# A change to a kernel

A Trainium2 kernel in raw Bass. Each change is traced through the code before it is run; then its result is given, and at the end why.

## The inputs

From the reference program:

~~~python
D_MODEL = 1024
BATCH = 1
SEQ = 1024
DEPTH = 1
CHUNK = 64
CONV_DIM = 512
CONV_WIDTH = 31
SB_HEADS = 8
SB_HEAD_DIM = 64
SB_DIM = SB_HEADS * SB_HEAD_DIM
Q_BLOCK = 128
N_BRANCH = 2
PEER_HEADS = 8
PEER_KEY_DIM = 256
PEER_HALF = PEER_KEY_DIM // 2
N_KEYS = 128
N_EXPERTS = N_KEYS * N_KEYS
PEER_TOPK = 16
TOKEN_BLOCK = 128
LN_EPS = 1e-5
DEEPNORM_ALPHA = (2.0 * DEPTH) ** 0.25
DEEPNORM_BETA = (8.0 * DEPTH) ** -0.25
COL_CONV = 0
COL_Q = COL_CONV + 2 * CONV_DIM
COL_K = COL_Q + SB_DIM
COL_V = COL_K + SB_DIM
COL_GATE = COL_V + SB_DIM
IN_COLS = COL_GATE + N_BRANCH * D_MODEL
kernel_name = "hybrid_conv_stickbreak_peer_deepnorm"
_drawn_inputs = setup_inputs
def setup_inputs(seed: int = 0) -> dict:
    key = jax.random.key(seed)
    ks = jax.random.split(key, 24)
    L, D = DEPTH, D_MODEL
    f32 = jnp.float32
    nrm = lambda k, shape, s: jax.random.normal(k, shape, f32) * s
    x = jax.random.normal(ks[0], (BATCH, SEQ, D), f32)
    w_in = nrm(ks[1], (L, D, IN_COLS), D ** -0.5)
    col_scale = jnp.ones((IN_COLS,), f32).at[COL_V:COL_GATE].set(DEEPNORM_BETA)
    w_in = w_in * col_scale
    b_in = nrm(ks[2], (L, IN_COLS), 0.02)
    conv_w_dw = nrm(ks[3], (L, CONV_WIDTH, CONV_DIM), CONV_WIDTH ** -0.5)
    conv_b_dw = nrm(ks[4], (L, CONV_DIM), 0.02)
    conv_ln_g = 1.0 + nrm(ks[5], (L, CONV_DIM), 0.02)
    conv_ln_b = nrm(ks[6], (L, CONV_DIM), 0.02)
    conv_w_pw2 = nrm(ks[7], (L, CONV_DIM, D), DEEPNORM_BETA * CONV_DIM ** -0.5)
    conv_b_pw2 = nrm(ks[8], (L, D), 0.02)
    sb_w_o = nrm(ks[9], (L, SB_DIM, D), DEEPNORM_BETA * SB_DIM ** -0.5)
    w_out = nrm(ks[10], (L, D, D), DEEPNORM_BETA * D ** -0.5)
    b_out = nrm(ks[11], (L, D), 0.02)
    ln1_g = 1.0 + nrm(ks[12], (L, D), 0.02)
    ln1_b = nrm(ks[13], (L, D), 0.02)
    peer_w_q = nrm(ks[14], (L, D, PEER_HEADS * PEER_KEY_DIM), D ** -0.5)
    peer_keys_1 = nrm(ks[15], (L, PEER_HEADS, N_KEYS, PEER_HALF), PEER_HALF ** -0.5)
    peer_keys_2 = nrm(ks[16], (L, PEER_HEADS, N_KEYS, PEER_HALF), PEER_HALF ** -0.5)
    peer_u = nrm(ks[17], (L, N_EXPERTS, D), D ** -0.5)
    peer_v = nrm(ks[18], (L, N_EXPERTS, D), DEEPNORM_BETA)
    ln2_g = 1.0 + nrm(ks[19], (L, D), 0.02)
    ln2_b = nrm(ks[20], (L, D), 0.02)
    return {"x": x, "w_in": w_in, "b_in": b_in,
            "conv_w_dw": conv_w_dw, "conv_b_dw": conv_b_dw,
            "conv_ln_g": conv_ln_g, "conv_ln_b": conv_ln_b,
            "conv_w_pw2": conv_w_pw2, "conv_b_pw2": conv_b_pw2,
            "sb_w_o": sb_w_o, "w_out": w_out, "b_out": b_out,
            "ln1_g": ln1_g, "ln1_b": ln1_b,
            "peer_w_q": peer_w_q, "peer_keys_1": peer_keys_1, "peer_keys_2": peer_keys_2,
            "peer_u": peer_u, "peer_v": peer_v,
            "ln2_g": ln2_g, "ln2_b": ln2_b}
def setup_inputs(seed=0):
    import zlib
    import numpy as np
    out = dict(_drawn_inputs(seed))
    spreads = {}
    factors = {'b_in': 3.204,
     'conv_b_dw': 3.484,
     'conv_ln_g': 4.199,
     'conv_ln_b': 4.323,
     'conv_b_pw2': 2.834,
     'ln2_g': 2.836,
     'ln2_b': 2.949}
    for name, (base, spread) in spreads.items():
        noise = np.random.default_rng([zlib.crc32(name.encode()), seed]).standard_normal(out[name].shape)
        drawn = base * np.exp(spread * noise) if base else spread * noise
        out[name] = __import__('jax').numpy.asarray(drawn.astype(out[name].dtype))
    for name, factor in factors.items():
        out[name] = (out[name] * factor).astype(out[name].dtype)
    return out
~~~

## The kernel

This version passes the check below. Parts that the changes do not touch are left out, as marked.

~~~python
import math
from contextlib import ExitStack
import concourse.bass as bass
from concourse import mybir
F32 = mybir.dt.float32
F32R = mybir.dt.float32r
BF16 = mybir.dt.bfloat16
U32 = mybir.dt.uint32
ALU = mybir.AluOpType
ACT = mybir.ActivationFunctionType
AX_X = mybir.AxisListType.X
P = 128
# ... lines 13 to 20 left out
PAD = TAPS - 1
HEADS = 8
DH = 64
PAIRS = HEADS // 2
PH = 8
NKEY = 128
# ... lines 27 to 33 left out
QUAD = 32
# ... lines 35 to 43 left out
    def __init__(self, eng, sem, base=0, started=None):
        self.eng, self.sem, self.base, self.n, self.started = eng, sem, base, 0, started
# ... lines 46 to 54 left out
        self.sem, self.spent = sem, spent
def wait_again(eng, again, value):
    eng.wait_ge(again.sem, again.spent + value)
# ... lines 58 to 64 left out
DENSE = 2
GB = NB - DENSE
TURNS = GB * PH
STEPS = TOPK // 2
# ... lines 69 to 84 left out
def stick_step(u):
    G = ATT0 + u // BLK * sum(STICK_STEPS) + sum(STICK_STEPS[:u % BLK])
# ... lines 87 to 119 left out
TAIL = 3
V_STEPS = 31
U_STEPS = TURNS * STEPS - U0 - V_STEPS - TAIL
PICK0 = 32 * STEPS
PICK_PARTS = 4
NT = NKEY
CH = 8
GROUPS = DENSE * P // 4
GT = 32
NGT = DENSE * P // GT
USLOTS = 6
VSLOTS = 6
AHEAD = 2
HALF_CH = CH // 2
NQ = NT // HALF_CH
G_STEP0 = PICK0 + DENSE * PH * PICK_PARTS - U0
G_STEPS = 24
KEPT = 2
def g_first(o):
    return GROUPS * o // G_STEPS
def g_full(i):
    return G_STEP0 + next(o for o in range(1, G_STEPS + 1) if g_first(o) >= GROUPS // NGT * (i + 1))
def v_chunk(c):
    return (c - KEPT) % (NT // CH)
def v_expert(n):
    return v_chunk(n // CH) * CH + n % CH
def u_first(s):
    return NT * s // U_STEPS
def v_first(v):
    return NT * v // V_STEPS
def w_step(q):
    return U_STEPS + max(v for v in range(V_STEPS) if v_first(v) <= q * HALF_CH)
def place(pb):
    return NB - 1 if pb == GB - 1 else pb
def dense_head(k):
    return (1 + k // DENSE) % PH
def build(nc, xT_d, x_d, w_proj_d, w_v_d, w_mix_d, w_out_d, slabs_d, uv_d, ut_d, cols_d, bv_d,
          b_out_d, ln1_g_d, ln1_b_d, ln2_g_d, ln2_b_d, g_d, act_d, out_d):
    ctx = ExitStack()
    with ctx:
# ... lines 160 to 283 left out
        act_out = [at(8 * i, CH, DENSE * P) for i in range(2)]
        act_q = [at(4 * i, HALF_CH, DENSE * P) for i in range(4)]
        w_lo_q = [w_lo_bytes[:, i * D:(i + 1) * D].rearrange("p (a b) -> p a b", b=DENSE * P) for i in range(4)]
        w_hi_q = [w_hi2_bytes[:, i * D:(i + 1) * D].rearrange("p (a b) -> p a b", b=DENSE * P) for i in range(4)]
        g_in = [at(16 + 8 * i, NGT, CH * GT) for i in range(2)]
        g_out = [[(0, NKEY, at(168, NKEY, GT))],
                 [(0, NKEY // 2, at(48, NKEY // 2, GT)), (NKEY // 2, NKEY, at(64, NKEY // 2, GT))]]
# ... lines 291 to 293 left out
        picks = at(28, DENSE, 3, P)
        picksT = at(25, DENSE, 3, P)
# ... lines 296 to 302 left out
        dense_y = [at(64 + 4 * j, D) for j in range(DENSE)]
# ... lines 304 to 454 left out
        u_in = [Again(xT_in[i], 32 if i < PAIRS else 16) for i in range(USLOTS)]
        u_used = Again(z_done, 32)
        act_ready = Again(rest_done, 32)
        act_stored = [Again(wout_in[i], 16) for i in range(2)]
# ... lines 459 to 466 left out
        g_read = Again(out_read, 4)
        g_stored = [Again(wv_in, 16), Again(bv_in, 16)]
# ... lines 469 to 471 left out
        v_used = Again(branch_done, 8)
        g_loaded = [Again(wconv_in[i], 64) for i in range(2)]
        act_loaded = [Again(u_in[i].sem, u_in[i].spent + 16 * len(range(i, NT, USLOTS))) for i in range(4)]
        w_mul = Again(mix_step, 8)
# ... lines 476 to 503 left out
        def _(sp_eng):
# ... lines 505 to 521 left out
            def load_conv(c, j):
# ... lines 523 to 526 left out
                src = w_proj_d[2 * c + j, :, :].rearrange("p (a b) -> p a b", b=HALF)
                sp_eng.dma_start(kT[:, 2 * j:2 * j + 2, 0:HALF], src).then_inc(wconv_in[j], 16)
# ... lines 529 to 557 left out
            def load_slab_late(i, half):
                _, h = SLABS[i]
                if half == 0:
                    if i > LATE_SLAB:
                        sp_eng.wait_ge(q_psum, 2 * i - 1)
                    cs = slice(0, KD * P)
                else:
                    if i > LATE_SLAB:
                        sp_eng.wait_ge(score_psum, i)
                    cs = slice(KD * P, KD * 2 * P + 2 * NKEY)
# ... lines 568 to 574 left out
            def store_last(half):
                hs = slice(half * HALF, (half + 1) * HALF)
                sp_eng.wait_ge(out_ready, NB + half)
                sp_eng.dma_start(out_d[row_of(GB - 1):row_of(GB - 1) + P, hs], pre2[:, hs]).then_inc(stored, 16)
# ... lines 579 to 582 left out
            def load_part(i):
                if i >= 4:
                    sp_eng.wait_ge(part_done, i - 3)
                if i < 2 * PAIRS:
                    src = w_proj_d[(3 * CC + i) if i < PAIRS else (2 * CC + i - PAIRS), :, :]
                else:
                    k = 2 * (i - 2 * PAIRS)
                    src = w_v_d[:, k:k + 2, :]
                sp_eng.dma_start(w_part[i % 4], src).then_inc(w_in[i % 4], 16)
            def load_xT_late(p):
                sp_eng.wait_ge(z_late, 2 * BLK * (p + 1))
                sp_eng.dma_start(xT_late[:, 2 * p:2 * p + 2, :], xT_d[:, 2 * p:2 * p + 2, 1, :]).then_inc(xT_in[p], 16)
            def load_wout_late(q):
                sp_eng.dma_start(w_out_late[q], w_out_d[:, 2 * q:2 * q + 2, :]).then_inc(w_in[q], 16)
            load_slab(0)
            sp_eng.dma_start(xT_part, xT_d[:, :, 1, :]).then_inc(xT_part_in, 16)
            load_x(1)
            load_slab(1)
            load_slab(2)
            load_x(2)
            load_x(3)
            load_slab(3)
            sp_eng.wait_ge(wout_done, BLK)
            sp_eng.dma_start(ln2_g_bc[0:1, :], ln2_g_d.partition_broadcast(1)).then_inc(rows_in, 16)
            sp_eng.dma_start(ln2_b_bc[0:1, :], ln2_b_d.partition_broadcast(1)).then_inc(rows_in, 16)
            for i in range(4, LATE_SLAB):
                if i - 4 < 2 * (CC - 1):
                    load_conv((i - 2) // 2, 1 - i % 2)
                load_slab(i)
            sp_eng.wait_ge(y_read, 1)
            load_part(0)
            sp_eng.wait_ge(score_psum, LATE_SLAB)
            for i in range(1, 4):
                load_part(i)
            sp_eng.wait_ge(conv_late_done, CC)
            sp_eng.dma_start(bv_bc, bv_d.partition_broadcast(P)).then_inc(bv_late_in, 16)
            store_out(0)
            for i in range(4, PARTS):
                load_part(i)
            load_xT_late(0)
            store_out(1)
            for p in range(1, PAIRS):
                load_xT_late(p)
            last_unit = PAIRS * BLK - 1
            sp_eng.wait_ge(att_late_done, 2 * last_unit + 2)
            sp_eng.wait_ge(turned_late, 4 * last_unit + 2)
            load_w_late(0)
            sp_eng.wait_ge(turned_late, 4 * last_unit + 4)
            sp_eng.wait_ge(y_read, 2)
            load_w_late(1)
            sp_eng.wait_ge(values_late, 2 * last_unit + 2)
            load_wout_late(0)
            load_w_late(2)
            sp_eng.wait_ge(idx_ready, START + 2 * 3 * PH)
            sp_eng.dma_start(x_in[1], x_d[row_of(BLK):row_of(BLK) + P, :]).then_inc(x_loaded, 16)
            sp_eng.dma_start(b_out_bc[1][0:1, :], b_out_d.partition_broadcast(1)).then_inc(rows_in, 16)
            sp_eng.dma_start(ln1_g_bc[1][0:1, :], ln1_g_d.partition_broadcast(1)).then_inc(rows_in, 16)
            sp_eng.dma_start(ln1_b_bc[1][0:1, :], ln1_b_d.partition_broadcast(1)).then_inc(rows_in, 16)
            load_w_late(3)
            load_w_late(4)
            store_out(2)
            load_w_late(5)
            load_w_late(6)
            load_w_late(7)
            sp_eng.wait_ge(branch_late, KD - 1)
            load_wout_late(1)
            sp_eng.wait_ge(gate_late_psum, 2 * KD)
            load_wout_late(2)
            load_wout_late(3)
            load_x(BLK + 1)
            load_x(BLK + 2)
            sp_eng.wait_ge(wout_done, BLK + 3)
            for half in range(2):
                load_slab_late(LATE_SLAB, half)
            load_x(BLK + 3)
            for half in range(2):
                load_slab_late(LATE_SLAB + 1, half)
            def load_u(n):
                if n == 0:
                    sp_eng.wait_ge(score_psum, LATE_SLAB + 1)
                    sp_eng.wait_ge(wout_done, NB)
                if n == USLOTS - 1:
                    sp_eng.wait_ge(y_read, BLK)
# ... lines 666 to 705 stand in the diff
                    s0 = (i - LATE_SLAB - 3) * STEPS
                    if n == (USLOTS - 1 if s0 < 0 else u_first(s0 + 2) + USLOTS):
# ... lines 708 to 733 stand in the diff
                sp_eng.dma_start(out_d[row_of(GB + j):row_of(GB + j) + P, :], dense_y[j]).then_inc(stored, 16)
            for half in range(2):
                store_last(half)
            sp_eng.wait_ge(stored, 16 * (NB + 1))
        @block.gpsimd
        def _(pool):
            for s in psum_read + expert_used + [idx_ready, idx_copied]:
                pool.sem_inc(s, START)
            for j in range(CC):
                pool.memset(conv_in[:, j, HALF:HALF + PAD], 0.0).then_inc(pad_ready, 1)
            pool.memset(mean_w[1], 1.0 / CONV).then_inc(consts, 1)
            pool.memset(ones_row[:, :], 1.0).then_inc(consts, 1)
            pool.memset(two_eyes, 0.0).then_inc(pool_step, 1)
            pool.memset(quad_eye, 0.0).then_inc(pool_step, 1)
            pool.iota(live[:, 0:P].bitcast(mybir.dt.int32), pattern=[[1, P]], base=0, channel_multiplier=0)
            pool.iota(iota_i[:, :], pattern=[[1, TOPK]], base=0, channel_multiplier=0).then_inc(consts, 1)
            def ones_where(tile, n, base):
                return pool.affine_select(out=tile, in_=tile, compare_op=ALU.not_equal, fill=1.0, base=base,
                                          pattern=[[-1, n]], channel_multiplier=1)
            pool.wait_ge(pool_step, 2)
            for r in range(P // QUAD):
                last = ones_where(quad_eye, QUAD, -r * QUAD)
                if r < 3:
                    last.then_inc(pool_step, 1)
                    pool.wait_ge(pool_step, 3 + r)
            last.then_inc(consts, 1)
            ones_where(two_eyes[:, 0:P], P, 0).then_inc(consts, 1)
            ones_where(two_eyes[:, P:2 * P], P, 0).then_inc(consts, 1)
            pool.wait_ge(v_read, BLK)
            pool.memset(starts[:, P:HALF], 0.0).then_inc(starts_ready, 1)
            pool.tensor_copy(starts[:, 0:P], ident).then_inc(starts_ready, 1)
            for k in range(2):
                pool.memset(stick[:, k, 0:1], 0.0).then_inc(stick_zero, 1)
            with pool.Fori(0, TURNS) as t:
                for s in range(TOPK):
                    if s % RING == 0:
                        wait_alone(pool, idx_ready, START + t * 2 + (s // RING + 1), consts)
                        pool.tensor_copy(idx_now[:, s:s + RING],
                                         idx_f[:, s:s + RING]).then_inc(idx_copied, 1)
                        wait_alone(pool, idx_copied, START + t * 2 + (s // RING + 1), consts)
                    wait_alone(pool, expert_used[s % RING], START + t * 2 + s // RING, consts)
                    pool.indirect_dma_start(
                        out=ring[:, s % RING, :], out_offset=None, in_=uv_d,
                        in_offset=bass.IndirectOffsetOnAxis(ap=idx_now[:, s:s + 1], axis=0),
                    ).then_inc(gathered[s % RING], 16)
        @block.tensor
        def _(pe):
            pe.wait_ge(consts, 6)
            with pe.Fori(0, 4) as it:
                for j in range(4):
                    pe.wait_ge(w1_split, it * 4 + j + 1)
                    pe.wait_ge(psum_read[j], START + it)
                    for k in range(KD):
                        if j == 0:
                            pe.wait_ge(x_split, k + 1)
                        last = split_products(ps[:, 2 * j + 1, :], (w1_hi_r[:, j, k, :], w1_lo_r[:, j, k, :]),
                                              (x_hi_r[:, k, :], x_lo_r[:, k, :]), k == 0, k == KD - 1)
                    last.then_inc(proj_done, 1)
            def value_block(b):
                j = b % 4
                if j % 2 == 1:
                    pe.wait_ge(psum_read[j // 2], START + CC)
                for k in range(KD):
                    if b == BLK:
                        pe.wait_ge(wv_split, k + 1)
                    ts = slice(j * P, (j + 1) * P)
                    last = split_products(ps[:, j, :], (x_hi_r[:, k, ts], x_lo_r[:, k, ts]),
                                          (wv_hi_r[:, k, :], wv_lo_r[:, k, :]), k == 0, k == KD - 1)
                last.then_inc(v_done, 1)
            def conv_mean(h, bank):
                for c in range(CC):
                    last = nc.tensor.matmul(ps[:, bank, :], mean_w[h], conv_h[h][:, c, :], start=(c == 0), stop=(c == CC - 1))
                last.then_inc(mean_done, 1)
            def conv_var(h, bank):
                for c in range(CC):
                    pe.wait_ge(squared, CC * (1 - h) + c + 1)
                    last = nc.tensor.matmul(ps[:, bank, :], mean_w[h], conv_sq[h][:, c, :], start=(c == 0), stop=(c == CC - 1))
                last.then_inc(var_done, 1)
            for b in range(BLK, NB):
                value_block(b)
            pe.wait_ge(psum_read[2], START + CC)
            pe.wait_ge(psum_read[3], START + CC)
            def scores_of(n):
# ... lines 817 to 822 left out
                for hd in range(2):
                    r = slice(hd * DH, (hd + 1) * DH)
# ... lines 825 to 839 left out
            def values_of(n):
# ... lines 841 to 848 left out
                for m in range(NB - b):
                    for hd in range(2):
                        r = slice(hd * DH, (hd + 1) * DH)
# ... lines 852 to 856 left out
            def gate_group(n):
# ... lines 858 to 861 left out
                for k in range(KD):
                    ws = slice(g * D + k * P, g * D + (k + 1) * P)
# ... lines 864 to 883 left out
            for m in range(KD):
# ... lines 885 to 887 left out
                for y, hi, lo in ((0, conv_hi_r, conv_lo_r), (1, att_hi_r, att_lo_r)):
                    if m == 0 and y == 1:
                        pe.wait_ge(out_read, PAIRS)
                    for k in range(CC):
                        ws = slice(y * HALF + k * P, y * HALF + (k + 1) * P)
# ... lines 893 to 950 left out
            def first_queries():
# ... lines 952 to 954 left out
                def first_scores(half):
                    hs = slice(half * P, (half + 1) * P)
                    pe.wait_ge(q_ready, half + 1)
                    return nc.tensor.matmul(ps[:, 4 + half, 0:NKEY], qT_block[:, half, :], keys[:, hs], start=True, stop=True)
# ... lines 959 to 1009 left out
            def experts(t, g):
# ... lines 1011 to 1014 left out
                for turn in range(4):
                    s, h = 2 * g + turn // 2, turn % 2
                    cs = slice(D + h * HALF, D + (h + 1) * HALF)
                    for r in range(P // QUAD):
                        out = (r + turn) % 4 * QUAD
                        rows = slice(r * QUAD, (r + 1) * QUAD)
# ... lines 1021 to 1027 left out
            def merge(pb):
                y = y_bank(pb)
                for turn, part in ((1, pre2[:, 0:HALF]), (2, onehot_row), (3, pre2[:, HALF:2 * HALF])):
# ... lines 1031 to 1033 left out
                    for r in range(P // QUAD):
                        src = (r + turn) % 4 * QUAD
                        rows, out = slice(src, src + QUAD), slice(r * QUAD, (r + 1) * QUAD)
                        last = nc.tensor.matmul(ps[out, y + turn % 2, :], quad_eye[rows, :], part[rows, :],
# ... lines 1038 to 1089 left out
            def stick_scores(u, hd):
# ... lines 1091 to 1097 left out
                r = slice(hd * DH, (hd + 1) * DH)
# ... lines 1099 to 1113 left out
            def stick_values(u, hd):
# ... lines 1115 to 1119 left out
                r = slice(hd * DH, (hd + 1) * DH)
# ... lines 1121 to 1150 left out
            def beside(t, g):
                G = t * STEPS + g
                c, odd = divmod(t - 1, 2)
# ... lines 1154 to 1193 left out
                j, o = divmod(G - OUT0, 4)
# ... lines 1195 to 1213 left out
            def turn_picks(j):
                pe.wait_ge(score_ready, len(SLABS))
                wait_again(pe, picked, DENSE * PH)
# ... lines 1217 to 1219 left out
            def u_tile(n):
# ... lines 1221 to 1223 left out
                if n >= 4 and n % 2 == 0:
                    wait_again(pe, act_ready, n // 2 - 1)
                wait_again(pe, u_in[n % USLOTS], 16 * (n // USLOTS + 1))
                o = n % 2 * 2 * P
                for k in range(KD):
                    last = nc.tensor.matmul(ps[:, 5 + n % 4 // 2, o:o + 2 * P], u_slot[n % USLOTS][:, k, :],
                                            x1T[:, BLK - DENSE:BLK, k, :], start=(k == 0), stop=(k == KD - 1),
                                            skip_group_check=True)
                last.then_inc(u_used.sem, 1)
            def g_group(i):
                wait_again(pe, hot_ready, i + 1)
                if i == 0:
                    wait_again(pe, picks_ready, DENSE)
                if i >= 2:
                    wait_again(pe, g_read, i - 1)
# ... lines 1239 to 1242 left out
            def v_tile(n):
                if n == 0:
                    wait_again(pe, act_ready, NT // 2)
                    wait_again(pe, g_read, GROUPS)
                q, i = divmod(n, HALF_CH)
# ... lines 1248 to 1250 left out
                for j in range(DENSE):
                    js = slice(j * P, (j + 1) * P)
                    for h in range(2):
                        hs = slice(h * HALF, (h + 1) * HALF)
                        last = split_products(ps[:, 4 + 2 * j + h, :], (w_hi_q[q % 4][:, i, js], w_lo_q[q % 4][:, i, js]),
                                              (v_hi_r[n % VSLOTS][:, hs], v_lo_r[n % VSLOTS][:, hs]), n == 0, n == NT - 1)
                last.then_inc(v_used.sem, 1)
            def dense(s):
                if s == G_STEP0:
                    for j in range(DENSE):
                        turn_picks(j)
                if 0 <= s < U_STEPS:
                    for n in range(u_first(s), u_first(s + 1)):
# ... lines 1264 to 1268 left out
                v = s - U_STEPS
# ... lines 1270 to 1327 left out
        def _(act):
# ... lines 1329 to 1473 left out
            def score_out(i):
# ... lines 1475 to 1479 left out
                if j0 == 0:
                    r = c * BLK * PH + h
                    act.wait_ge(idx_ready, START + 2 * r)
                    src = ps[:, score_bank(i) if slab_alone(i) else pair_bank(i, 0), 0:2 * NKEY]
                    last = nc.scalar.activation(live, src, ACT.Copy)
# ... lines 1485 to 1569 left out
            def late_sigmoid(m, g):
                act.wait_ge(gate_late_psum, 2 * m + g + 1)
                if m == 0:
                    act.wait_ge(values_late, 2 * BLK * PAIRS)
                else:
                    act.wait_ge(mixed_late, m)
                b = m + C_GA + g * KD
                nc.scalar.activation(gate_late[:, g, :], ps[:, 4 + g, :], ACT.Tanh, bias=half_bias[:, g * KD + m:g * KD + m + 1],
                                     scale=0.5).then_inc(gate_tanh, 1)
                act.wait_ge(gate_tanh, 2 * m + g + 1)
                nc.scalar.activation(gate_late[:, g, :], gate_late[:, g, :], ACT.Identity, bias=half_col[:, :],
                                     scale=0.5).then_inc(gate_late_ready, 1)
            def beside(t, g):
                G = t * STEPS + g
                c, odd = divmod(t - 1, 2)
                if 0 <= c < CC and odd == 0 and g == (6 if c == 0 else 4):
                    late_glu_gate(c)
                if t == 10 and 2 <= g < 2 + CC:
                    conv_square(0, g - 2)
                if t == 10 and g == 6:
                    conv_std(0, 7)
                if t == 11 and g == 5:
                    conv_swish(0)
                i, o = divmod(G - PART0 - 2, 2)
                if 0 <= i < 2 * PAIRS and o == 0:
                    part_out(i)
                for u in range(PAIRS * BLK):
                    o, o1 = G - stick_step(u), G - stick_step(u) - second_head(u)
                    if o1 == 2:
                        stick_kq(u, 1, 0)
                    if o1 == 3:
                        stick_kq(u, 1, 1)
                    if u % BLK == BLK - 1 and o1 == 4:
                        stick_out(u // BLK)
                    if o == 0:
                        stick_tanh(u, 0)
                    if o1 == 0:
                        stick_tanh(u, 1)
                    if o == 2:
                        stick_kq(u, 0, 0)
                    if o == 3:
                        stick_kq(u, 0, 1)
                if MIX0 <= G < MIX0 + MIX_STEPS * KD:
                    m, o = late_mix(G - MIX0)
                    if o in (2, 4):
                        late_sigmoid(m, o // 4)
                j, o = divmod(G - OUT0, 4)
                if 1 <= j <= BLK and o == 0:
                    std1(BLK + j - 1)
                if 1 <= j <= BLK and o == 2:
                    x1T_out(BLK + j - 1)
            def dense_act(n):
                c, i = n // CH, n % CH
                wait_again(act, u_used, n + 2)
                if i == 0 and c >= 2:
                    wait_again(act, act_stored[c % 2], 16 * (c // 2))
                nc.scalar.activation(act_out[c % 2][:, i:i + 2, :].rearrange("p a b -> p (a b)"), ps[:, 5 + n % 4 // 2, :],
                                     ACT.Gelu).then_inc(act_ready.sem, 1)
            def g_group(i):
                wait_again(act, g_psum, i + 1)
                b, q = i * 4 // GT, i * 4 % GT
                if q == 0 and b >= 2:
                    wait_again(act, g_stored[b % 2], 16 * len(g_out[b % 2]) * (b // 2))
                for n1, n2, tile in g_out[b % 2]:
                    last = nc.scalar.activation(tile[:, :, q:q + 4],
                                                ps[:, (4, 7)[i % 2], :].rearrange("p (t a) -> p a t", a=P)[:, n1:n2, :], ACT.Copy)
                last.then_inc(g_read.sem, 1)
            def round_v(n):
                wait_again(act, v_in[n % VSLOTS], 16 * (n // VSLOTS + 1))
                if n == 2:
                    wait_again(act, u_used, NT)
                if n >= VSLOTS:
                    wait_again(act, v_used, n - VSLOTS + 1)
                nc.scalar.activation(v_hi_r[n % VSLOTS], v_raw[n % VSLOTS], ACT.Copy).then_inc(v_rounded.sem, 1)
            def round_w(q):
                wait_again(act, w_mul, q + 1)
                if q == 0:
                    act.wait_ge(q_ready, 2 * len(SLABS))
                if q == 2:
                    wait_again(act, u_used, NT)
# ... lines 1650 to 1655 stand in the diff
                    wait_again(act, d_shifted, k + 1)
                    nc.scalar.activation(d_soft, d_soft, ACT.Exp, accum_out=d_den).then_inc(d_exp.sem, 1)
                s = G - U0
                if s == G_STEP0:
                    for j in range(DENSE):
                        wait_again(act, picks_turned, j + 1)
                        nc.scalar.activation(picksT[:, j, :, :].rearrange("p b c -> p (b c)"), ps[:, (4, 7)[j], 0:3 * P],
                                             ACT.Copy).then_inc(picks_ready.sem, 1)
                if 0 <= s < U_STEPS:
                    for n in range(u_first(s), u_first(s + 1)):
                        if n % 2 == 1:
                            dense_act(n - 1)
                o = s - G_STEP0
                if 0 <= o < G_STEPS:
                    for i in range(g_first(o), g_first(o + 1)):
                        g_group(i)
                v = s - U_STEPS
                if -1 <= v < V_STEPS:
                    for n in range(v_first(v) + AHEAD if v >= 0 else 0, min(v_first(v + 1) + AHEAD, NT)):
                        round_v(n)
# ... lines 1676 to 1681 stand in the diff
            def select(t, g):
                i = slab_in_turn(t)
                if i is None:
                    return
                if slab_alone(i):
                    if g == (1 if t == 0 else 6):
                        q_block_out(i)
                    if g == (4 if t == 0 else 7):
                        score_out(i)
                    return
                if g == (2 if beside_u(i) else 5):
                    q_chunk_out(i, 0)
                if g == (5 if beside_u(i) else 6):
                    q_chunk_out(i, 1)
                if g == (6 if beside_u(i) else 7):
                    score_out(i)
            def spread_out(n):
                act.wait_ge(rows_psum, n + 1)
                bank = row_bank(n)
                nc.scalar.activation(spread_rows[n], ps_flat[:, bank * HALF:(bank + 2) * HALF],
                                     ACT.Copy).then_inc(rows_spread, 1)
            def x1T_out_half(half):
                act.wait_ge(turned_half, half + 1)
                out = x1T[:, 0, CC * half:CC * half + CC, :].rearrange("p a b -> p (a b)")
                last = nc.scalar.activation(out, ps[:, 4 + half, :], ACT.Copy).then_inc(x1T_half, 1)
                if half == 1:
                    act.wait_ge(x1T_half, 2)
                    act.sem_inc(x1T_ready, 1)
            act.wait_ge(mixed, 1)
            nc.scalar.activation(rden[:, :], eps_col[:, :], ACT.Sqrt)
            std1(0)
            x1T_out_half(0)
            x1T_out_half(1)
            for half in range(2):
                hs = slice(half * NKEY, (half + 1) * NKEY)
                act.wait_ge(q_psum, half + 1)
                nc.scalar.activation(qT_block[:, half, :], ps[:, 2 + half, 0:P], ACT.Copy).then_inc(q_ready, 1)
                if half == 0:
                    act.wait_ge(turned_half, 3)
                else:
                    act.wait_ge(score_psum, 1)
                nc.scalar.activation(live[:, hs], ps[:, 4 + half, 0:NKEY],
                                     ACT.Copy).then_inc(x1T_half if half == 0 else score_ready, 1)
            q_block_out(1)
            soft_exp(0)
            score_out(1)
            std1(1)
            for t in range(TURNS):
                act.wait_ge(gates_ready, t + 1)
                steps = Steps(act, gelu_step, t * TOPK)
                for g in range(STEPS):
                    if t % PH == 0 and t >= PH and g == 0:
                        odd_out(t // PH - 1)
                    if g == 4 and t + 1 < TURNS:
                        soft_exp(t + 1)
                    expert_weights(t, g, steps)
                    if t == 1 and g == 0:
                        x1T_out(1)
                        x1T_out(2)
                    if t == 1 and g == 1:
                        x1T_out(3)
                    if t % PH == 0 and t >= 1 and g == 4:
                        finish_std(t // PH - 1)
                    select(t, g)
                    beside(t, g)
                    for n in rows_at(t * STEPS + g):
                        spread_out(n)
                    dense(t * STEPS + g)
                    if t == 0 and g in (1, 6):
                        std1(2 + g // 4)
                assert steps.n == TOPK
            odd_out(GB - 1)
            finish_std(NB - 1)
        @block.vector
        def _(dve):
            nc.vector.memset(eps_col[:, :], EPS).then_inc(eps_ready, 1)
            nc.vector.memset(half_col[:, :], 0.5).then_inc(eps_ready, 1)
            def split_w1(i):
                j = i % 4
                dve.wait_ge(w1_rounded, i + 1)
# ... lines 1762 to 1774 left out
            def conv_tap(steps, c, k):
                tap = c * TAPS + C_CW + k
                src = conv_in[:, c, PAD - k:PAD - k + HALF]
                out = conv_h[1][:, c, :]
                if k == 0:
                    ins = nc.vector.tensor_scalar(out, src, cols[:, tap:tap + 1], cols[:, C_CB + c:C_CB + c + 1],
                                                  ALU.mult, ALU.add)
                else:
                    ins = nc.vector.scalar_tensor_tensor(out=out, in0=src, scalar=cols[:, tap:tap + 1], in1=out,
# ... lines 1784 to 1806 left out
            def split_gates(m):
                for g in range(2):
                    gs = slice(g * D, (g + 1) * D)
# ... lines 1810 to 1830 left out
            def early_tap(i):
                c, k = divmod(i, TAPS)
# ... lines 1833 to 1936 left out
            def x1_norm(pb):
# ... lines 1938 to 1943 left out
                for half in range(2):
                    hs = slice(half * HALF, (half + 1) * HALF)
                    norm_scale(x1[0][:, 0, hs], x_in[0][:, hs], ln1_b_bc[0][:, hs]).then_inc(x1_half, 1)
# ... lines 1947 to 2002 left out
            def first_index(steps, k):
                ks = slice(8 * k, 8 * k + 8)
# ... lines 2005 to 2034 left out
            def finish(pb, part):
                if part == 0:
                    dve.wait_ge(y_read, place(pb) + 1)
                    norm_stats(pre2, Steps(dve, ln2_step, place(pb) * 2), var2_ready)
                if part == 1:
                    norm_centre(pre2, ln2_g_bc, var2_ready, place(pb))
                if part == 2:
                    norm_rstd(Steps(dve, ln2_step, place(pb) * 2 + 1), std2_ready, place(pb))
                if part == 3 and pb < GB - 1:
                    norm_scale(pre2, pre2, ln2_b_bc).then_inc(out_ready, 1)
                if part == 3 and pb == GB - 1:
                    for half in range(2):
                        hs = slice(half * HALF, (half + 1) * HALF)
                        norm_scale(pre2[:, hs], pre2[:, hs], ln2_b_bc[:, hs]).then_inc(out_ready, 1)
            def dense_sums(j):
                pb, n, y = GB + j, GB - 1 + j, dense_y[j]
                wait_again(dve, v_used, NT)
# ... lines 2052 to 2061 left out
            def dense_pick(k, part, steps):
                h, j = dense_head(k), k % DENSE
                scores = store[:, BLK - DENSE - 1 + j, h, :]
                if part == 0:
                    dve.wait_ge(score_ready, LATE_SLAB + h + 1 if h >= ALONE_LATE else len(SLABS))
                if part < 2:
                    s_half = scores[:, part * NKEY:(part + 1) * NKEY]
                    for i in range(2):
                        top = d_top_v[:, part, 8 * i:8 * i + 8]
                        steps.link(nc.vector.max(top, s_half))
                        steps.link(nc.vector.max_index(d_top_i[:, part, 8 * i:8 * i + 8], top, s_half))
                        if i == 0:
                            steps.link(nc.vector.match_replace(s_half, top, s_half, NEG))
                if part == 2:
# ... lines 2076 to 2085 left out
                if part == 3:
# ... lines 2087 to 2096 left out
                if part == 4:
# ... lines 2098 to 2101 left out
            def hot_group(i):
                if i == 0:
                    wait_again(dve, picks_ready, DENSE)
# ... lines 2105 to 2115 left out
            def dense(G):
                k, part = divmod(G - PICK0, PICK_PARTS)
                if 0 <= k < DENSE * PH:
                    dense_pick(k, part, pick_steps)
                    if part == 3:
# ... lines 2121 to 2126 left out
                for q in range(NQ):
                    if s == w_step(q) - 1:
                        wait_again(dve, w_high, q + 1)
                        nc.vector.tensor_tensor(w_lo_q[q % 4], act_q[q % 4], w_hi_q[q % 4].bitcast(F32),
                                                ALU.subtract).then_inc(w_low.sem, 1)
                v = s - U_STEPS
                if -1 <= v < V_STEPS:
                    for n in range(v_first(v) + AHEAD if v >= 0 else 0, min(v_first(v + 1) + AHEAD, NT)):
# ... lines 2135 to 2137 left out
                for q in range(NQ):
                    if s == w_step(q) - 2:
                        c = q // 2
                        if q < 2 * KEPT:
                            wait_again(dve, act_ready, (NT - KEPT * CH + HALF_CH * (q + 1)) // 2)
                        else:
                            wait_again(dve, act_loaded[q % 4], 16 * (q // 4))
                        wait_again(dve, g_loaded[c % 2], 32 * (c // 2 + 1))
                        a = act_q[q % 4].rearrange("p i (b t) -> p i b t", t=GT)
                        g4 = g_in[c % 2].rearrange("p b (i t) -> p i b t", t=GT)
                        nc.vector.tensor_tensor(a, a, g4[:, q % 2 * HALF_CH:(q % 2 + 1) * HALF_CH, :, :],
                                                ALU.mult).then_inc(w_mul.sem, 1)
                j = s - U_STEPS - V_STEPS
                if 1 <= j <= DENSE:
                    dense_norm(j - 1)
                if 0 <= j < DENSE:
# ... lines 2154 to 2165 left out
            def late_tap(i):
                c, k = divmod(i, TAPS)
                tap = C_CW + c * TAPS + k
                src, out = conv_in_late[c % 2][:, PAD - k:PAD - k + HALF], conv_h[0][:, c, :]
                if k == 0:
                    ins = nc.vector.tensor_scalar(out, src, cols[:, tap:tap + 1], cols[:, C_CB + c:C_CB + c + 1],
                                                  ALU.mult, ALU.add)
                else:
                    ins = nc.vector.scalar_tensor_tensor(out=out, in0=src, scalar=cols[:, tap:tap + 1], in1=out,
# ... lines 2175 to 2213 left out
            def beside(t, g):
                G = t * STEPS + g
                c, odd = divmod(t - 1, 2)
# ... lines 2217 to 2243 left out
                j, o = divmod(G - OUT0, 4)
# ... lines 2245 to 2251 left out
            def pick(r, part, steps):
                k = part % 2
                if part == 0:
# ... lines 2255 to 2258 left out
                if part == 2 and r == 0:
                    dve.wait_ge(score_ready, 1)
                if part < 4:
                    topk_half(steps, r, part // 2, k)
                elif part < 6:
# ... lines 2264 to 2269 left out
            for part in range(5):
                pick(0, part, steps)
# ... lines 2272 to 2305 left out
            for part in range(4):
                finish(GB - 1, part)
def kernel(x, w_in, b_in, conv_w_dw, conv_b_dw, conv_ln_g, conv_ln_b, conv_w_pw2, conv_b_pw2, sb_w_o,
# ... lines 2309 to 2354 left out
    spread = nc.dram_tensor("spread_dram", (NGT, P, GT * NKEY), F32).ap()
    acts = nc.dram_tensor("acts_dram", (NT // CH, P, CH * DENSE * P), F32).ap()
# ... lines 2357 to 2359 left out
~~~

## The check

Each version is built for the chip and then run in the instruction-level simulator with its race detector on. The run must end, and the outputs must be finite and agree with the reference within bounds. A version can fail by a data race, a semaphore race, a deadlock, NaN or inf, wrong values, a read of memory that it has not written, or a refusal by the build. The simulator fills memory that was never written with NaN and refuses most reads of bytes that still belong to an earlier tile.

## Change 1, to the kernel above

~~~diff
--- before.py
+++ after.py
@@ -666,40 +666,17 @@
                 if n >= USLOTS:
                     wait_again(sp_eng, u_used, n - USLOTS + 1)
                 sp_eng.dma_start(u_slot[n % USLOTS].rearrange("p a b -> p (a b)"), ut_d[n, :, :]).then_inc(u_in[n % USLOTS].sem, 16)
-            def store_act(c):
-                wait_again(sp_eng, act_ready, CH // 2 * (c + 1))
-                sp_eng.dma_start(act_d[c, :, :], act_out[c % 2].rearrange("p a b -> p (a b)")).then_inc(act_stored[c % 2].sem, 16)
-            def store_g(i):
-                wait_again(sp_eng, g_read, GT // 4 * (i + 1))
-                for n1, n2, tile in g_out[i % 2]:
-                    sp_eng.dma_start(g_d[i, :, n1 * GT:n2 * GT],
-                                     tile.rearrange("p a b -> p (a b)")).then_inc(g_stored[i % 2].sem, 16)
             def load_v(n):
                 if n == 0:
                     sp_eng.wait_ge(score_psum, len(SLABS))
+                    for i in range(2):
+                        wait_again(sp_eng, g_stored[i], 16 * len(g_out[i]) * NGT // 2)
                 if n >= VSLOTS:
                     wait_again(sp_eng, v_used, n - VSLOTS + 1)
                 elif n >= 4:
                     wait_again(sp_eng, u_used, NT)
                 e = v_expert(n) * P
                 sp_eng.dma_start(v_raw[n % VSLOTS], uv_d[e:e + P, D:2 * D]).then_inc(v_in[n % VSLOTS].sem, 16)
-            def load_g(c, part):
-                if c == 0 and part == 0:
-                    for i in range(2):
-                        wait_again(sp_eng, g_stored[i], 16 * len(g_out[i]) * NGT // 2)
-                if c >= 2:
-                    wait_again(sp_eng, w_mul, 2 * c - 2)
-                bs, e = slice(part * NGT // 2, (part + 1) * NGT // 2), v_chunk(c) * CH * GT
-                src = g_d[bs, :, e:e + CH * GT].rearrange("a p b -> p a b")
-                sp_eng.dma_start(g_in[c % 2][:, bs, :], src).then_inc(g_loaded[c % 2].sem, 16)
-            def load_act(q):
-                if q == 2 * KEPT:
-                    for i in range(2):
-                        wait_again(sp_eng, act_stored[i], 16 * (NT // CH - KEPT) // 2)
-                wait_again(sp_eng, v_used, HALF_CH * (q - 3))
-                hs = slice(q % 2 * HALF_CH * DENSE * P, (q % 2 + 1) * HALF_CH * DENSE * P)
-                sp_eng.dma_start(act_q[q % 4].rearrange("p a b -> p (a b)"),
-                                 act_d[v_chunk(q // 2), :, hs]).then_inc(act_loaded[q % 4].sem, 16)
             for n in range(NT):
                 load_u(n)
                 for i in range(LATE_SLAB + 2, len(SLABS)):
@@ -708,26 +685,10 @@
                         load_slab_late(i, 0)
                     if n == (USLOTS - 1 if s0 < 0 else u_first(s0 + 7) + USLOTS):
                         load_slab_late(i, 1)
-                if n % CH == 0 and n >= 2 * CH:
-                    store_act(n // CH - 2)
-                for i in range(NGT):
-                    if n == u_first(g_full(i)) + USLOTS:
-                        store_g(i)
                 for pb in (BLK - 1, BLK):
                     if n == u_first((pb + 2) * PH * STEPS - STEPS * PH - U0 + STEPS + 1) + USLOTS:
                         store_out(pb)
-            for i in range(NGT):
-                if u_first(g_full(i)) + USLOTS >= NT:
-                    store_g(i)
-            for c in range(2):
-                for part in range(2):
-                    load_g(c, part)
             for n in range(NT):
-                if n % 4 == 2 and 2 * KEPT <= (n + 6) // 4 < NQ:
-                    load_act((n + 6) // 4)
-                c, o = divmod(n + 11, CH)
-                if o in (0, 4) and 2 <= c < NT // CH:
-                    load_g(c, o // 4)
                 load_v(n)
             for j in range(DENSE):
                 sp_eng.wait_ge(out_ready, GB + j)
@@ -1650,6 +1611,31 @@
                 if q >= 4:
                     wait_again(act, v_used, HALF_CH * (q - 3))
                 nc.scalar.activation(w_hi_q[q % 4], act_q[q % 4], ACT.Copy).then_inc(w_high.sem, 1)
+            def store_act(c):
+                wait_again(act, act_ready, CH // 2 * (c + 1))
+                act.dma_start(act_d[c, :, :], act_out[c % 2].rearrange("p a b -> p (a b)")).then_inc(act_stored[c % 2].sem, 16)
+            def store_g(i):
+                wait_again(act, g_read, GT // 4 * (i + 1))
+                for n1, n2, tile in g_out[i % 2]:
+                    act.dma_start(g_d[i, :, n1 * GT:n2 * GT],
+                                     tile.rearrange("p a b -> p (a b)")).then_inc(g_stored[i % 2].sem, 16)
+            def load_g(c, part):
+                if c == 0 and part == 0:
+                    for i in range(2):
+                        wait_again(act, g_stored[i], 16 * len(g_out[i]) * NGT // 2)
+                if c >= 2:
+                    wait_again(act, w_mul, 2 * c - 2)
+                bs, e = slice(part * NGT // 2, (part + 1) * NGT // 2), v_chunk(c) * CH * GT
+                src = g_d[bs, :, e:e + CH * GT].rearrange("a p b -> p a b")
+                act.dma_start(g_in[c % 2][:, bs, :], src).then_inc(g_loaded[c % 2].sem, 16)
+            def load_act(q):
+                if q == 2 * KEPT:
+                    for i in range(2):
+                        wait_again(act, act_stored[i], 16 * (NT // CH - KEPT) // 2)
+                wait_again(act, v_used, HALF_CH * (q - 3))
+                hs = slice(q % 2 * HALF_CH * DENSE * P, (q % 2 + 1) * HALF_CH * DENSE * P)
+                act.dma_start(act_q[q % 4].rearrange("p a b -> p (a b)"),
+                                 act_d[v_chunk(q // 2), :, hs]).then_inc(act_loaded[q % 4].sem, 16)
             def dense(G):
                 k, part = divmod(G - PICK0, PICK_PARTS)
                 if 0 <= k < DENSE * PH and part == 3:
@@ -1676,6 +1662,19 @@
                 for q in range(NQ):
                     if s == w_step(q) - 2:
                         round_w(q)
+                for c in range(NT // CH - KEPT):
+                    if 1 <= s <= U_STEPS and u_first(s - 1) <= c * CH + CH - 1 < u_first(s):
+                        store_act(c)
+                for i in range(NGT):
+                    if s == g_full(i):
+                        store_g(i)
+                for c in range(NT // CH):
+                    if s == (U_STEPS - 4 if c < 2 else w_step(2 * c - 3) - 1):
+                        for part in range(2):
+                            load_g(c, part)
+                for q in range(2 * KEPT, NQ):
+                    if s == w_step(q - 3):
+                        load_act(q)
                 j = s - U_STEPS - V_STEPS
                 if 0 <= j < DENSE:
                     finish_std(GB - 1 + j)
~~~

### Trace

1. The diff, hunk by hunk.
 - SP hunk 1 removes `store_act`, `store_g`, `load_g` and `load_act`. It adds to `load_v(0)` the two waits on `g_stored[i]`.
 - SP hunk 2 removes their calls. The `load_u` loop keeps slabs and `store_out`; the `load_v` loop keeps only `load_v(n)`.
 - ACT hunk 1 adds the four functions issued through `act.dma_start`. They touch `act_out`, `act_q`, `g_out`, `g_in`, `act_d`, `g_d`, and semaphores `act_stored`, `g_stored`, `g_loaded`, `act_loaded`.
 - ACT hunk 2 calls them inside `dense(G)`, after the `round_w` loop, in the order `store_act`, `store_g`, `load_g`, `load_act`.

2. Constants. 1024 tokens in blocks of 128 give NB = 8, so GB = 6 and TURNS = 48; STEPS = 8, for 384 steps. U_STEPS = 384 - U0 - 31 - 3 = 350 - U0. G_STEP0 = 256 + 64 - U0 = 320 - U0. U0's own line is left out. NT = 128, NQ = 32, KEPT = 2.

3. Are the removed SP waits carried over? The old `load_g(0, 0)` stood before `load_v(0)` and waited for all G stores. `load_v(0)` now carries that wait itself: counts 16·1·8//2 = 64 for `g_stored[0]` and 16·2·4 = 128 for `g_stored[1]`. The old SP order also put every `store_act` before `load_v`. The activations live in `act_out` at 0 to 16 KiB, and their reuse is guarded in `dense_act` by `act_stored`, so that protection stays.

4. `store_act(c)`. The condition `u_first(s - 1) <= c * CH + CH - 1 < u_first(s)` places it one step after tile 8c+7 was activated. For c = 0, tile 7 comes with `dense_act(6)`, the fourth `act_ready`, and the wait is for 4. For c = 13 it is 56 after `dense_act(110)`. Can `dense_act(8c)` wait for a store that ACT issues later? Chunk c needs store c-2, whose last tile is 8c-9, while `dense_act(8c)` runs with tile 8c+1, ten tiles later. A step would have to hold about ten tiles for trouble. U_STEPS is G_STEP0 + 30, so the rate is at most 128/30, under five per step. Closed.

5. `store_g(i)`. `g_full(0)` is G_STEP0 + 3, since 64·3//24 = 8; `g_full(7)` is G_STEP0 + 24 = 344 - U0. The groups up to 8(i+1) were run by ACT in earlier steps, and `g_read` is waited for, so the DMA reads finished bytes. `g_group(16)` at o = 6 needs `g_stored[0]` at 16, from `store_g(0)` at o = 3. `g_group(24)` at o = 9 needs `store_g(1)`, issued at o = 6. Closed.

6. `load_g` for c < 2 comes at U_STEPS - 4 = 346 - U0, two steps after `store_g(7)`. `g_in[1]` covers 24 to 32 KiB and so overlaps `picksT` (25 to 28) and `picks` (28 to 31). Can it overwrite picks still in use? ACT first waits for every `g_stored`, which follows all 64 G groups, and those follow the hot groups that read the picks. The waits are on ACT's own queue before all four DMAs. The read of `g_d` after its writes is covered by the same full counts, and the Trainium skill's page on DMA (bandwidth and descriptors) says the full increment is what shows that data has landed. Could `g_in` hit a u slot still being read? The slot addresses are left out; the old `load_g` ran with only 122 u tiles known used and all six slots live, so an overlap would already have been open there.

7. Legality: ACT-issued DMA is a hardware-queue DMA, plain copies with equal dtypes. Nothing is refused on that ground.

8. Now `w_step`, because the late calls hang on it. `v_first(v)` = 128v//31: v = 5 gives 20, 6 gives 24, 7 gives 28, 8 gives 33, 9 gives 37. With U for U_STEPS, `w_step(q)` takes the largest v with `v_first(v) <= 4q`:
 - q = 1: U+1; q = 4: U+4; q = 5: U+5 (20 <= 20 < 24); q = 7: U+7 (28 <= 28).
 - q = 8: 28 <= 32 < 33, so again U+7.
 - q = 9: 33 <= 36 < 37, so U+8.
 Up to q = 7 the step is U+q; from q = 8 on it is U+q-1.

9. First trip of `load_act`: q = 4 at `w_step(1)` = U+1. It waits `v_used` 4, and tiles 0 to 3 need `round_v` and `round_w(0)` from steps already issued. It also waits for `act_stored` 16·14//2 = 112 on each, from seven stores each. DVE multiplies q = 4 at `w_step(4) - 2` = U+2, one step later. ACT's `round_w(4)` is at U+2 too, after `load_act(4)` at U+1. Fine. The same gap holds for q = 5 (U+2 against U+3), 6 and 7 (U+4 against U+5).

10. Trip q = 8. `load_act(8)` is called at s == `w_step(5)` = U+5. `round_w(8)` is called at s == `w_step(8) - 2` = U+5. Both fall in the same `dense` call, so which comes first in ACT's stream? The hunk shows `if s == w_step(q) - 2: round_w(q)` as context above, and the loop with `load_act(q)` below. ACT therefore meets `round_w(7)`, `round_w(8)`, then `load_act(8)`.

11. What does `round_w(8)` wait for? `wait_again(act, w_mul, q + 1)`, nine multiplications. The ninth is DVE's multiplication for q = 8. As 8 >= 2·KEPT, it first takes `wait_again(dve, act_loaded[q % 4], 16 * (q // 4))`: slot 0 at 32 past the base. The base of `act_loaded[0]` is `u_in[0].spent` plus 16 for each u load in that slot, so those loads cannot supply it. `load_act(4)` supplies 16; only `load_act(8)` supplies the other 16.

12. Can anything else raise `w_mul` to nine or issue the load? `w_mul` is incremented only by that DVE multiplication, in q order, and q = 0 to 7 give eight. SP no longer has `load_act`. ACT's stream is in order, so the DMA cannot be issued past the blocked wait. The cycle is `round_w(8)` on ACT → `w_mul` 9 → DVE multiplication 8 → `act_loaded[0]` 32 → `load_act(8)` behind `round_w(8)` on ACT. No timing breaks it. In the old code SP issued this load on a separate stream.

13. Remaining places. `load_g(4)` is at `w_step(5) - 1` = U+4, waits `w_mul` 6 (q = 5, done at U+3), and serves q = 8 at U+5: fine. From q = 11 on both steps shift together and the one-step gap returns (`load_act(11)` at U+7, `round_w(11)` at U+8). For q = 9 and 10 the pairs are U+6 with `w_step(9) - 2` = U+6, and U+7 with U+7, the same trap, never reached.

14. Weighing. The stores and first loads close on printed waits, and no earlier race was found among them. The cycle at step U_STEPS + 5 is certain on every schedule and independent of U0. The forecast is a deadlock: ACT stops in `round_w(8)`, DVE before its ninth multiplication, then PE and SP behind them.

Verdict before the run: it deadlocks (chance of passing: 3 in 100).

### Result

The version deadlocked.

~~~text
DeadlockException: Deadlock detected!
simulate(): machine quiescent with 40 timeline(s) still parked — deadlock:
  core 0 I-12243: parked on SemWait { wait: SyncWait { sync_type: semaphore, id: 163, ant_name: Some("sigs_ready"), wait_mode: sem_ge_imm, wait_value: Some(43), wait_reg: None }, receive_overhead_ns: 29 }
  core 0 I-12
~~~

## Trying a fix

Steps 10 to 13 found it. The cut message names only `sigs_ready` at 43, likely PE's wait for a split value tile behind ACT's `round_w(8)`. The repair must issue `load_act(q)` before `round_w(q)` when both share a step, which also covers q = 9 and 10.

~~~diff
--- before.py
+++ after.py
@@ -1660,4 +1660,7 @@
                     for n in range(v_first(v) + AHEAD if v >= 0 else 0, min(v_first(v + 1) + AHEAD, NT)):
                         round_v(n)
+                for q in range(2 * KEPT, NQ):
+                    if s == w_step(q - 3):
+                        load_act(q)
                 for q in range(NQ):
                     if s == w_step(q) - 2:
@@ -1673,7 +1676,4 @@
                         for part in range(2):
                             load_g(c, part)
-                for q in range(2 * KEPT, NQ):
-                    if s == w_step(q - 3):
-                        load_act(q)
                 j = s - U_STEPS - V_STEPS
                 if 0 <= j < DENSE:
~~~

At U+5 `load_act(8)` now needs only `v_used` 20, whose tiles need nothing from `round_w(7)` or `round_w(8)`. The new risk is `load_act(11)` at U+7, which waits for `v_used` 32 ahead of `round_w(10)`; tiles 28 to 31 need w quarter 7 and value tiles rounded earlier in ACT's stream, so it closes. Slot reuse keeps its `v_used` guard. Left-out addresses and a late race hidden by the stop remain as smaller risks. Chance of passing: 88 in 100.

The patched version passed the check.

The run confirms that issuing `load_act(q)` before `round_w(q)` in `dense` ends the deadlock, and it also tested the moved stores and `load_g`; the patched version was not run on a chip. The patch cures the fault and keeps the loads on ACT. It gives up `round_w` running ahead of the load in a shared step. Reading `sigs_ready` as PE's wait was a guess at left-out lines, which the pass does not settle.

## Why change 1 failed

The deciding rule comes from the code: in one stream, a wait must not stand before the only instruction that can lead to its being met. Before the change SP issued the load from its own stream, so ACT's wait for `w_mul` could not hold it back.

A chip would hang too (not run): the Trainium skill's page on DMA puts a DMA's semaphore wait on the issuing sequencer, and its PSUM page calls ScalarE's queue strict FIFO.

The trace in hindsight. The forecast of a deadlock was right. Steps 8 to 12 decided it. The recount agrees, including the same collision at q = 9 and 10 and the one-step gap from q = 11.

Step 4 is false in "A step would have to hold about ten tiles for trouble". The store comes one step after tile 8c-9, so trouble needs tiles 8c-9 to 8c+1, eleven of them, within two consecutive steps. At 128/30 a step, two steps hold at most nine, so its conclusion stands. That rate presumes that G_STEP0 is not negative, and U0's line is left out.

Step 9 gives one pair of steps for q = 6 and 7. It holds for q = 7; for q = 6 the pair is U+3 against U+4, with the same gap.

The pass of the patched version settles the doubts on the moved stores and on `load_g` for the simulator alone.

To carry over. When DMA issues move from a separate queue into a compute engine's own stream, compute for every index which step each load and each wait that depends on it falls in, especially where integer division makes a step slip. Check that the load stands before such a wait in that stream: in an earlier step, or in the same step and written first.
